# A change to a kernel

A Trainium2 kernel in Tile. Each change is traced through the code before it is run; then its result is given, and at the end why.

## The inputs

From the reference program:

~~~python
D_MODEL = 1024
BATCH = 1
SEQ = 1024
DEPTH = 1
N_META = 16
GRID_W = 64
EXPAND = 2
D_MIX = EXPAND * D_MODEL
GLA_WIDTH = D_MIX // 2
GLA_HEADS = 4
GLA_DV = GLA_WIDTH // GLA_HEADS
GLA_DK = GLA_DV // 2
GLA_KEY_WIDTH = GLA_HEADS * GLA_DK
GLA_GATE_RANK = 16
GLA_TAU = 16.0
GLA_CHUNK = 64
NA_WIDTH = D_MIX - GLA_WIDTH
NA_HEAD_DIM = 64
NA_HEADS = NA_WIDTH // NA_HEAD_DIM
NA_WIN_H_MAX = 8
NA_WIN_W = 16
RMS_EPS = 1e-6
IN_SPLIT_WIDTHS = (GLA_KEY_WIDTH, GLA_KEY_WIDTH, GLA_WIDTH, GLA_GATE_RANK, GLA_GATE_RANK, GLA_WIDTH,
                   NA_WIDTH, NA_WIDTH, NA_WIDTH, NA_WIDTH)
D_IN_PROJ = sum(IN_SPLIT_WIDTHS)
kernel_name = "hybrid_gla_natten_meta_encoder"
_drawn_inputs = setup_inputs
def setup_inputs(seed: int = 0) -> dict:
    key = jax.random.key(seed)
    ks = jax.random.split(key, 16)
    f32 = jnp.float32
    nrm = lambda k, s, sc: jax.random.normal(k, s, f32) * sc
    return {
        "x": nrm(ks[0], (BATCH, SEQ, D_MODEL), 1.0),
        "meta_tokens": nrm(ks[1], (N_META, D_MODEL), 1.0),
        "norm_g": 1.0 + nrm(ks[2], (DEPTH, D_MODEL), 0.02),
        "w_in": nrm(ks[3], (DEPTH, D_MODEL, D_IN_PROJ), D_MODEL ** -0.5),
        "w_decay_fwd": nrm(ks[4], (DEPTH, GLA_GATE_RANK, GLA_KEY_WIDTH), GLA_GATE_RANK ** -0.5),
        "b_decay_fwd": nrm(ks[5], (DEPTH, GLA_KEY_WIDTH), 0.1),
        "w_decay_bwd": nrm(ks[6], (DEPTH, GLA_GATE_RANK, GLA_KEY_WIDTH), GLA_GATE_RANK ** -0.5),
        "b_decay_bwd": nrm(ks[7], (DEPTH, GLA_KEY_WIDTH), 0.1),
        "gla_out_norm_g": 1.0 + nrm(ks[8], (DEPTH, GLA_DV), 0.02),
        "q_norm_g": 1.0 + nrm(ks[9], (DEPTH, NA_HEAD_DIM), 0.02),
        "k_norm_g": 1.0 + nrm(ks[10], (DEPTH, NA_HEAD_DIM), 0.02),
        "rpb": nrm(ks[11], (DEPTH, NA_HEADS, 2 * NA_WIN_H_MAX - 1, 2 * NA_WIN_W - 1), 0.02),
        "meta_bias": nrm(ks[12], (DEPTH, NA_HEADS, N_META), 0.02),
        "w_out": nrm(ks[13], (DEPTH, D_MIX, D_MODEL), D_MIX ** -0.5),
    }
def setup_inputs(seed=0):
    import zlib
    import numpy as np
    out = dict(_drawn_inputs(seed))
    spreads = {}
    factors = {'norm_g': 3.417,
     'b_decay_fwd': 4.758,
     'b_decay_bwd': 4.898,
     'gla_out_norm_g': 7.612,
     'q_norm_g': 8.0,
     'k_norm_g': 8.0,
     'rpb': 8.0,
     'meta_bias': 8.0}
    for name, (base, spread) in spreads.items():
        noise = np.random.default_rng([zlib.crc32(name.encode()), seed]).standard_normal(out[name].shape)
        drawn = base * np.exp(spread * noise) if base else spread * noise
        out[name] = __import__('jax').numpy.asarray(drawn.astype(out[name].dtype))
    for name, factor in factors.items():
        out[name] = (out[name] * factor).astype(out[name].dtype)
    return out
~~~

## The kernel

This version passes the check below. Parts that the changes do not touch are left out, as marked.

~~~python
import heapq
from contextlib import ExitStack
import concourse.bass as bass
import concourse.tile as tile
from concourse import mybir
from concourse._compat import with_exitstack
F32 = mybir.dt.float32
F32R = mybir.dt.float32r
U32 = mybir.dt.uint32
AF = mybir.ActivationFunctionType
OP = mybir.AluOpType
AX = mybir.AxisListType
PSUM = bass.MemoryType.PSUM
DRAM = bass.MemoryType.DRAM
EPS = 1e-6
BIG = 1.0e30
NKB = 8
NPAIR = 8
BLK = 132
MSLOT = 32
START_BLOCK = (0, 1, 3, 5)
NW = 9
class Sched:
    def __init__(self):
        self.pe = 0.0
        self.heap = []
        self.n = 0
        self.filler = None
        self.done = set()
        self.fill = 0.0
    def defer(self, ns, fn):
        state = []
        def once():
            if not state:
                state.append(1)
                fn()
        self.n += 1
        heapq.heappush(self.heap, (self.pe + ns, self.n, once))
        return once
    def adv(self, ns):
        self.pe += ns
        while self.heap and self.heap[0][0] <= self.pe:
            heapq.heappop(self.heap)[2]()
    def flush(self):
        while self.heap:
            heapq.heappop(self.heap)[2]()
    def step_filler(self):
        if self.filler is None:
            return False
        try:
            c = next(self.filler)
        except StopIteration:
            self.filler = None
            return False
        self.adv(c)
        self.fill += c
        return True
    def until(self, key):
        while key not in self.done:
            if not self.step_filler():
                self.flush()
                assert key in self.done, key
# ... lines 63 to 102 left out
):
    nc = tc.nc
    pe, dve, act, pool, sp = nc.tensor, nc.vector, nc.scalar, nc.gpsimd, nc.sync
    S = Sched()
    ctx.enter_context(tc.manual_schedule())
    def f32(ap):
        return ap.bitcast(F32)
    psum = ctx.enter_context(tc.tile_pool(name="psum", bufs=2, space=PSUM))
    dram = ctx.enter_context(tc.tile_pool(name="dram", bufs=1, space=DRAM))
    con = ctx.enter_context(tc.tile_pool(name="con", bufs=1))
    wp = ctx.enter_context(tc.tile_pool(name="wp", bufs=NW))
    shr = ctx.enter_context(tc.tile_pool(name="shr", bufs=4))
    upool_cm = tc.tile_pool(name="upool", bufs=1, side="right")
    upool = upool_cm.__enter__()
    o_scr = dram.tile([16, 128, 1024], F32, name="o_scr")
    v_scr = dram.tile([4, 1024, 256], F32, name="v_scr")
    def ps_tile(tag, name, bufs):
        return psum.tile([128, 512], F32, tag=tag, name=name, bufs=bufs)
    ident = con.tile([128, 128], F32, name="ident")
    epsm = con.tile([128, 8], F32, name="epsm")
    pool.memset(epsm, -0.5)
    gk_t = con.tile([128, 1], F32, name="gk_t")
    qkg_t = con.tile([128, 2], F32, name="qkg_t")
    def rstd(dst, ss, inv_n, eng_n):
        pool.tensor_scalar(dst, ss, inv_n, EPS, OP.mult, OP.add)
        pool.tensor_tensor(dst, dst, epsm[: dst.shape[0], :eng_n], OP.pow)
    pieces = []
    def add_block(key, aps, pack=1):
        pieces.extend((key, i, pack, a) for i, a in enumerate(aps))
# ... lines 132 to 144 left out
    NRAW = 5
    def piece_dma(j):
        if j < len(pieces):
            a = pieces[j][3]
            t = wp.tile([128, 512], F32, tag="raw", name=f"raw{j}", bufs=NRAW)
            sp.dma_start(t[:, : a.shape[1]], a)
            raw[j] = t
    def piece_split(j):
        if j < len(pieces):
            key, i, pack, a = pieces[j]
            n = a.shape[1]
            wh = wp.tile([128, 512], F32R, tag="wh", name=f"wh{j}")
            wl = wp.tile([128, 512], F32R, tag="wl", name=f"wl{j}")
# ... lines 158 to 169 left out
    def pump():
        piece_split(nsplit[0])
        nsplit[0] += 1
    uh = upool.tile([128, NKB, 1024], F32R, name="uh")
    ul = upool.tile([128, NKB, 1024], F32R, name="ul")
    um = upool.tile([128, NKB, 48], F32R, name="um")
    def zt_tile(name, pool_=None):
        if pool_ is not None:
            return pool_.tile([128, 1024], F32, tag="zt2", name=name, bufs=2)
        return shr.tile([128, 1024], F32, tag="zt", name=name, bufs=3)
    gbc = zt_tile("gbc")
    xt = {}
    def x_load(b, q):
        t = zt_tile(f"x{b}")
        if b == 8:
            q.dma_start(t[:16], meta)
        else:
            q.dma_start(t, xp[b])
        xt[b] = t
# ... lines 189 to 191 left out
    for j in range(NRAW):
        piece_dma(j)
    act.dma_start(ident, c_ident)
    act.dma_start(qkg_t, qkg)
    dve.tensor_tensor(gk_t, qkg_t[:, 0:1], qkg_t[:, 1:2], OP.mult)
    dve.tensor_scalar(gk_t, gk_t, 0.125, None, OP.mult)
    pool.memset(f32(um[:, :, 16:32]), 0.0)
    def u_vec(b):
        n = 16 if b == 8 else 128
        t = xt[b]
        j0 = ps_tile("ps", f"j0_{b}", 2)
        j1 = ps_tile("ps", f"j1_{b}", 2)
        st = shr.tile([128, 4], F32, tag="ust", name=f"ust{b}", bufs=2)
        act.activation(j0[:n], t[:n, :512], AF.Square, accum_out=st[:n, 0:1])
        act.activation(j1[:n], t[:n, 512:], AF.Square, accum_out=st[:n, 1:2])
        dve.tensor_tensor(st[:n, 2:3], st[:n, 0:1], st[:n, 1:2], OP.add)
        rstd(st[:n, 3:4], st[:n, 2:3], 1.0 / 1024, 1)
        dve.scalar_tensor_tensor(t[:n], t[:n], st[:n, 3:4], gbc[:n], OP.mult, OP.mult)
    def u_pe(b):
        n = 16 if b == 8 else 128
        t = xt.pop(b)
        for half in range(2):
            pt = ps_tile("pp", f"upt{b}_{half}", 2)
            for kk in range(4):
                k = 4 * half + kk
                pe.transpose(pt[:, kk * n : kk * n + n], t[:n, k * 128 : k * 128 + 128], ident[:n, :n])
            src = pt[:, : 4 * n].rearrange("p (k n) -> p k n", k=4)
            ks = slice(4 * half, 4 * half + 4)
            if b == 8:
                act.activation(um[:, ks, 0:16], src, AF.Copy)
                dve.tensor_tensor(um[:, ks, 32:48], src, f32(um[:, ks, 0:16]), OP.subtract)
            else:
                cs = slice(b * 128, b * 128 + 128)
                act.activation(uh[:, ks, cs], src, AF.Copy)
                dve.tensor_tensor(ul[:, ks, cs], src, f32(uh[:, ks, cs]), OP.subtract)
        S.adv(900)
    def mm3(ps, ah, al, bh, bl, start, stop):
        pe.matmul(ps, ah, bh, start=start, stop=False)
        pe.matmul(ps, ah, bl, start=False, stop=False)
        pe.matmul(ps, al, bh, start=False, stop=stop)
    def natural(key, b, c0, c1, pump_last=False):
        ps = ps_tile("pd", f"pn_{key[0]}{key[1]}_{b}", 2)
        cs = slice(b * 128, b * 128 + 128)
        for k in range(NKB):
            while (key, k) not in split:
                pump()
            wh, wl, last = split[(key, k)]
            mm3(ps[:, : c1 - c0], uh[:, k, cs], ul[:, k, cs], wh[:, c0:c1], wl[:, c0:c1], k == 0, k == NKB - 1)
            if pump_last and last:
                pump()
            yield 3 * (c1 - c0) / 2.4
        return ps
    def transposed(key, half, c0, pump_last=False):
        ps = ps_tile("pd", f"pz_{key[0]}{key[1]}_{c0}_{half}", 2)
        ts = slice(half * 512, half * 512 + 512)
        for k in range(NKB):
            while (key, k) not in split:
                pump()
            wh, wl, last = split[(key, k)]
            ws = slice(c0, c0 + 128)
            mm3(ps, wh[:, ws], wl[:, ws], uh[:, k, ts], ul[:, k, ts], k == 0, k == NKB - 1)
            if pump_last and last:
                pump()
            yield 648
        return ps
    def meta_natural(key, c0, c1):
        ps = ps_tile("pd", f"pm_{key[0]}{key[1]}", 2)
        for k in range(NKB):
            while (key, k) not in split:
                pump()
            wh, wl, last = split[(key, k)]
            pe.matmul(ps[:48, : c1 - c0], um[:, k, :], wh[:, c0:c1], start=k == 0, stop=False)
            pe.matmul(ps[:48, : c1 - c0], um[:, k, :], wl[:, c0:c1], start=False, stop=k == NKB - 1)
            yield 2 * max(107.0, (c1 - c0) / 2.4)
        return ps
    def seq_view(ap):
        return ap.rearrange("p (r b c) -> p b r c", r=16, b=8, c=8)
    zt = {}
    def gate_evac(ps, dst, half):
        act.activation(
            seq_view(dst)[:, 4 * half : 4 * half + 4],
            ps.rearrange("p (b r c) -> p b r c", b=4, r=16, c=8),
            AF.Copy,
        )
    na_stack = ExitStack()
    nap = na_stack.enter_context(tc.tile_pool(name="nap", bufs=1))
    K1 = [nap.tile([128, 9, BLK], F32R, name=f"K1_{a}") for a in range(2)]
    K2 = [nap.tile([128, 9, BLK], F32R, name=f"K2_{a}") for a in range(2)]
    Q2 = [[nap.tile([128, 256], F32R, name=f"Q2_{a}{e}") for e in range(2)] for a in range(2)]
    V0 = nap.tile([128, 8, 128], F32, name="V0")
    V1 = nap.tile([128, 8, 128], F32, name="V1")
    MB = nap.tile([128, 16, 36], F32R, name="MB")
    kmr = nap.tile([128, 36], F32, name="kmr")
    def na_static():
# ... lines 286 to 308 left out
        for lo in (0, 64):
            dve.tensor_copy(MB[lo : lo + 16], mbv[lo : lo + 16])
        mh = shr.tile([128, 1024], F32R, tag="zt", name="mh", bufs=3)
        mhv = mh[:, 0:576].rearrange("p (h m) -> p h m", h=16)
        for lo in (32, 96):
            dve.tensor_copy(mhv[lo : lo + 32], mbv[lo : lo + 32])
            dve.tensor_tensor(MB[lo : lo + 32], mbv[lo : lo + 32], f32(mhv[lo : lo + 32]), OP.subtract)
    nat, vnat, kvm = {}, {}, {}
    def dense_na(p):
        key = ("na", p)
        vn = nap.tile([128, 8, 128], F32, tag="vnat", name=f"vnat{p}")
        vnat[p] = vn
        nat[p] = []
        def tile_evac(ps, b):
            sq = nap.tile([128, 256], F32, tag="sq", name=f"sq{p}_{b}", bufs=2)
            ss = nap.tile([128, 4], F32, tag="ss", name=f"ss{p}_{b}", bufs=2)
            act.activation(sq, ps[:, 0:256], AF.Square)
            act.activation(vn[:, b, :], ps[:, 256:384], AF.Copy)
            dve.tensor_reduce(ss, sq.rearrange("p (a d) -> p a d", a=4), AX.X, OP.add)
            rstd(ss, ss, 1.0 / 64, 4)
            def fin():
                qk = nap.tile([128, 256], F32, tag="nat", name=f"nat{p}_{b}", bufs=12)
                dve.tensor_tensor(
                    qk.rearrange("p (a d) -> p a d", a=4),
                    ps[:, 0:256].rearrange("p (a d) -> p a d", a=4),
                    ss[:, :, None].to_broadcast([128, 4, 64]),
                    OP.mult,
                )
                nat[p].append(qk)
            S.defer(2200, fin)
        for b in range(8):
            if p == 0:
                if b + 1 < 8:
                    u_vec(b + 1)
                if b == 7:
                    na_static()
                    wt_load(0)
                    wt_load(1)
            ps = yield from natural(key, b, 0, 384)
            tile_evac(ps, b)
            if b == 2:
                ps = yield from meta_natural(key, 128, 384)
                kv = nap.tile([16, 256], F32, tag="kvm", name=f"kvm{p}", bufs=1)
                tmp = nap.tile([16, 256], F32, tag="kvt", name=f"kvt{p}", bufs=1)
                sm = nap.tile([16, 2], F32, tag="kvs", name=f"kvs{p}", bufs=1)
                act.activation(tmp, ps[32:48, 0:256], AF.Copy)
                dve.tensor_tensor(kv, ps[0:16, 0:256], tmp, OP.add)
                act.activation(tmp[:, 0:128], kv[:, 0:128], AF.Square)
                dve.tensor_reduce(sm, tmp[:, 0:128].rearrange("p (a d) -> p a d", a=2), AX.X, OP.add)
                rstd(sm, sm, 1.0 / 64, 2)
                def fin_m():
                    dve.tensor_tensor(
                        kv[:, 0:128].rearrange("p (a d) -> p a d", a=2),
                        kv[:, 0:128].rearrange("p (a d) -> p a d", a=2),
                        sm[:, :, None].to_broadcast([16, 2, 64]),
                        OP.mult,
                    )
                S.defer(2200, fin_m)
                kvm[p] = kv
            if p == 0 and b + 1 < 8:
                u_pe(b + 1)
                if b + 3 < 8:
                    x_load(b + 3, sp)
        S.defer(3500, lambda: S.done.add(("nat", p)))
        g = zt_tile(f"ng{p}")
        zt[("ng", p)] = g
        for half in range(2):
            ps = yield from transposed(key, half, 384, pump_last=half == 1)
            gate_evac(ps, g, half)
        act.activation(g, g, AF.Silu)
        yield 0
    def k_prep(p):
        vn, kv = vnat[p], kvm[p]
        sp.dma_start(V0[0:32], vn[0:32])
        sp.dma_start(V0[36:92], vn[32:88])
        sp.dma_start(V1[4:100], vn[32:128])
        for g in range(4):
            for b in (g, g + 4):
                sp.dma_start(V0[32:36, b], kv[4 * g : 4 * g + 4, 128:256])
                sp.dma_start(V1[0:4, b], kv[4 * g : 4 * g + 4, 128:256])
        for b, g in ((2, 3), (7, 0)):
            sp.dma_start(V0[124:128, b], kv[4 * g : 4 * g + 4, 128:256])
            sp.dma_start(V1[100:104, b], kv[4 * g : 4 * g + 4, 128:256])
        pm = ps_tile("pt", f"kmt{p}", 1)
        pe.transpose(pm[:, 0:16], kv[:, 0:128], ident[:16, :16])
        dve.tensor_scalar(
            kmr[:, 0:32].rearrange("p (a m) -> p a m", a=2),
            pm[:, None, 0:16].to_broadcast([128, 2, 16]),
            gk_t, None, OP.mult,
        )
        dve.tensor_scalar(kmr[:, 32:36], pm[:, 0:4], gk_t, None, OP.mult)
        km = kmr.rearrange("p (b m) -> p b m", b=9)
        for a in range(2):
            r = slice(64 * a, 64 * a + 64)
            o = slice(64 - 64 * a, 128 - 64 * a)
            ms = slice(MSLOT, MSLOT + 4)
            dve.tensor_copy(K1[a][r, :, ms], km[r])
            dve.tensor_tensor(K2[a][r, :, ms], km[r], f32(K1[a][r, :, ms]), OP.subtract)
            dve.tensor_copy(K2[a][o, :, ms], f32(MB[o, 2 * p + a]).rearrange("p (b m) -> p b m", b=9))
        yield ("w", 110)
        for hb in range(2):
            pt = ps_tile("pp", f"kt{p}_{hb}", 2)
            for bb in range(4):
                pe.transpose(pt[:, bb * 128 : bb * 128 + 128], nat[p][4 * hb + bb][:, 128:256], ident)
            src = pt.rearrange("p (b t) -> p b t", b=4)
            bs = slice(4 * hb, 4 * hb + 4)
            for a in range(2):
                r = slice(64 * a, 64 * a + 64)
                for d0, s0, n in ((0, 0, 32), (36, 32, 96)):
                    act.activation(K1[a][r, bs, d0 : d0 + n], src[r, :, s0 : s0 + n], AF.Copy, scale=gk_t[r])
                    dve.scalar_tensor_tensor(
                        K2[a][r, bs, d0 : d0 + n], src[r, :, s0 : s0 + n], gk_t[r],
                        f32(K1[a][r, bs, d0 : d0 + n]), OP.mult, OP.subtract,
                    )
                o = slice(64 - 64 * a, 128 - 64 * a)
                e0, e1 = 4 * hb, 4 * hb + 4 + hb
                pool.tensor_scalar(K1[a][o, e0:e1], f32(K1[a][r, e0:e1]), 1.0, 0.0, OP.mult, OP.add)
            yield ("w", 430)
    Q1 = {}
    def q_prep(p, i):
        pt = ps_tile("pt", f"qt{p}_{i}", 1)
        for bb in range(2):
            pe.transpose(pt[:, bb * 128 : bb * 128 + 128], nat[p][2 * i + bb][:, 0:128], ident)
        src = pt[:, 0:256].rearrange("p (b r c) -> p b r c", b=2, r=16, c=8)
        def v(ap):
            return ap.rearrange("p (r b c) -> p b r c", r=16, b=2, c=8)
        for a in range(2):
            r = slice(64 * a, 64 * a + 64)
            o = slice(64 - 64 * a, 128 - 64 * a)
            q2 = Q2[a][i % 2]
            q1 = nap.tile([128, 256], F32R, tag=f"Q1_{a}", name=f"Q1_{p}{a}{i}", bufs=2)
            act.activation(v(q2[r]), src[r], AF.Copy)
            dve.tensor_tensor(v(q1[o]), src[r], v(f32(q2[r])), OP.subtract)
            if i == 0:
                dve.tensor_copy(q1[r], f32(q2[r]))
            else:
                pool.tensor_scalar(q1[r], f32(q2[r]), 1.0, 0.0, OP.mult, OP.add)
            Q1[a] = (q1, q2)
    wt = {}
    def wt_load(head):
        if head < 16:
            t = nap.tile([128, 808], F32, tag="wt", name=f"wt{head}", bufs=3)
            sp.dma_start(t, wtab[head])
            wt[head] = t
    def chunks(i, R):
        w = 92 if R == 0 else 100
        if i in (0, 3):
            tail = 128 if R == 0 else 104
            return [(0, w), (w, w), (2 * w, tail)]
        return [(c * w, w) for c in range(4)]
    def qk(p, i, R, a):
        sb = START_BLOCK[i]
        w, k0 = (92, 0) if R == 0 else (100, 32)
        ps = ps_tile("ps", f"s{p}{i}{R}{a}", 2)
        q1, q2 = Q1[a]
        qs = slice(R * 128, R * 128 + 128)
        dst = ps[:, 0 : 4 * w].rearrange("p (b t) -> p b t", b=4)
        pe.matmul(dst, q1[:, qs], K1[a][:, sb : sb + 4, k0 : k0 + w], start=True, stop=False)
        pe.matmul(dst, q2[:, qs], K2[a][:, sb : sb + 4, k0 : k0 + w], start=False, stop=True)
        return ps
    NAT_NS = 8 * 3 * NKB * 160.0 + 2 * NKB * 107.0
    GATE_NS = 2 * NKB * 648.0
    GLA_NS = 4 * NKB * 648.0 + NKB * 214.0 + 2 * NKB * 120.0 + 8 * 3 * NKB * 120.0
    def attn(p):
        yield ("need", ("nat", p))
        yield from k_prep(p)
        q_prep(p, 0)
        yield ("w", 220)
        yield ("gap", 5500)
        units = [(i, R) for i in range(4) for R in range(2)]
        prev = None
        po = {}
        f0 = S.fill
        f1 = (p + 1) * (NAT_NS + GATE_NS) + (NAT_NS if p < 7 else GLA_NS - 9000.0)
        def softmax(u):
            i, R = u
            n = sum(chunks(i, R)[-1])
            mx = nap.tile([128, 4], F32, tag="mx", name=f"mx{p}{i}{R}", bufs=2)
            sm = nap.tile([128, 4], F32, tag="sm", name=f"sm{p}{i}{R}", bufs=2)
            Ps, norms = [], []
            for a in range(2):
                ps = qk(p, i, R, a)
                P = nap.tile([128, 400], F32, tag="P", name=f"P{p}{i}{R}{a}", bufs=4)
                off = (92 if i == 0 else 0) if R == 0 else 404 + (100 if i == 0 else 0)
                dve.tensor_tensor_reduce(
                    P[:, :n], ps[:, :n], wt[2 * p + a][:, off : off + n],
                    1.0, -3.0e38, OP.add, OP.max, mx[:, a : a + 1],
                )
                dve.tensor_scalar(mx[:, 2 + a : 3 + a], mx[:, a : a + 1], -1.0, None, OP.mult)
                act.activation(P[:, :n], P[:, :n], AF.Exp, bias=mx[:, 2 + a : 3 + a], accum_out=sm[:, a : a + 1])
                Ps.append(P)
            def norm(a):
                dve.reciprocal(sm[:, 2 + a : 3 + a], sm[:, a : a + 1])
                r = sm[:, 2 + a : 3 + a]
                if a == 0:
                    dve.tensor_scalar(Ps[a][:, :n], Ps[a][:, :n], r, None, OP.mult)
                else:
                    pool.tensor_scalar(Ps[a][:, :n], Ps[a][:, :n], r, 0.0, OP.mult, OP.add)
            return Ps, [S.defer(1500, lambda: norm(0)), S.defer(2100, lambda: norm(1))]
        def transposes(u, Ps, norm):
            i, R = u
            ch = chunks(i, R)
            PT = []
            for a in range(2):
                norm[a]()
                pp = ps_tile("pp", f"pp{p}{i}{R}{a}", 2)
                for c, (c0, w) in enumerate(ch):
                    pe.transpose(pp[:w, c * 128 : c * 128 + 128], Ps[a][:, c0 : c0 + w], ident)
                t = nap.tile([128, 512], F32, tag="PT", name=f"PT{p}{i}{R}{a}", bufs=3)
                w = ch[0][1]
                act.activation(t[:w, 0:256], pp[:w, 0:256], AF.Copy)
                w = ch[2][1]
                e = 128 * len(ch)
                dve.tensor_copy(t[:w, 256:e], pp[:w, 256:e])
                PT.append(t)
            return PT
        def pv(u, PT):
            i, R = u
            ch = chunks(i, R)
            if i % 2 == 0 and R == 0:
                po[0] = ps_tile("po", f"po{p}{i}", 1)
            u4 = (i % 2) * 2 + R
            V = V0 if R == 0 else V1
            for c, (c0, w) in enumerate(ch):
                for a in range(2):
                    pe.matmul(
                        po[0][64 * a : 64 * a + 64, u4 * 128 : u4 * 128 + 128],
                        V[:w, START_BLOCK[i] + c, 64 * a : 64 * a + 64],
                        PT[a][:w, c * 128 : c * 128 + 128],
                        start=c == 0, stop=c == len(ch) - 1,
                    )
            if u4 == 3:
                i0 = i - 1
                g = zt[("ng", p)]
                gv = g.rearrange("p (r i c) -> p i r c", r=16, i=4, c=16)[:, i0 : i0 + 2]
                dve.tensor_tensor(gv, po[0].rearrange("p (i r c) -> p i r c", i=2, r=16, c=16), gv, OP.mult)
                if i == 3:
                    sp.dma_start(o_scr[8 + p], g)
        for s in range(len(units) + 1):
            PT = None
            if prev is not None:
                PT = transposes(*prev)
# ... lines 551 to 574 left out
    G = {}
    def dense_gz(h):
        key = ("gz", h)
        q = zt_tile(f"gq{h}", gpool[0] if h % 2 else None)
        k = zt_tile(f"gk{h}", gpool[0] if h % 2 else None)
        for half in range(2):
# ... lines 581 to 585 left out
        ps = ps_tile("pd", f"pkm{h}", 2)
        for kk in range(NKB):
            wh, wl, _ = split[(key, kk)]
            pe.matmul(ps[:, 0:48], wh[:, 128:256], um[:, kk, :], start=kk == 0, stop=False)
            pe.matmul(ps[:, 0:16], wl[:, 128:256], um[:, kk, 0:16], start=False, stop=kk == NKB - 1)
            yield 214
        km = shr.tile([128, 32], F32, tag="gkm", name=f"gkm{h}", bufs=2)
        act.activation(km[:, 16:32], ps[:, 32:48], AF.Copy)
        dve.tensor_tensor(km[:, 0:16], ps[:, 0:16], km[:, 16:32], OP.add)
        kmT_g[h] = km
        for half in range(2):
            ps = yield from transposed(key, half, 128, pump_last=half == 1)
            gate_evac(ps, k, half)
        gz[h] = (q, k)
        S.done.add(("gz", h))
        yield 0
    rst = shr.tile([128, 9, 32], F32, tag="rst", name="rst", bufs=1)
    def r_prep():
        RS = G["RS"]
        pool.memset(f32(RS[96:128]), 0.0)
        for b in range(9):
            n = 16 if b == 8 else 128
            pt = ps_tile("pt", f"rt{b}", 1)
            pe.transpose(pt[:32, :n], rst[:n, b], ident[:n, :n])
            if b == 8:
                d = [RS[32 * j : 32 * j + 32, 1024:1040] for j in range(3)]
                s = pt[:32, :16]
            else:
                d = [seq_view(RS[32 * j : 32 * j + 32, 0:1024])[:, b] for j in range(3)]
                s = pt[:32, :128].rearrange("p (r c) -> p r c", r=16)
            act.activation(d[0], s, AF.Copy)
            dve.tensor_tensor(d[1], s, f32(d[0]), OP.subtract)
            act.activation(d[2], s, AF.Copy)
            yield ("w", 107)
            yield ("gap", 800)
    def gv_tile(h, name):
        if h == 0:
            return nap.tile([128, 256], F32, tag="nat", name=name, bufs=12)
        return gpool[0].tile([128, 256], F32, tag="gvst", name=name, bufs=2)
    def dense_gv(h):
        key = ("gv", h)
        n = 288 if h == 0 else 256
        for b in range(8):
            ps = yield from natural(key, b, 0, n, pump_last=b == 7)
            vt = gv_tile(h, f"gvst{h}_{b}")
            act.activation(vt, ps[:, :256], AF.Copy)
            if h == 0:
                act.activation(rst[:, b], ps[:, 256:288], AF.Copy)
            sp.dma_start(v_scr[h].rearrange("(r b c) d -> b r c d", r=16, b=8, c=8)[b], vt)
            if b == 2:
                ps = yield from meta_natural(key, 0, n)
                vm = shr.tile([16, 256], F32, tag="gvm", name=f"gvm{h}", bufs=2)
                tmp = gv_tile(h, f"gvt{h}")
                act.activation(tmp[:16], ps[32:48, :256], AF.Copy)
                dve.tensor_tensor(vm, ps[0:16, :256], tmp[:16], OP.add)
                vm_g[h] = vm
                if h == 0:
                    act.activation(rst[0:16, 8], ps[32:48, 256:288], AF.Copy)
                    dve.tensor_tensor(rst[0:16, 8], ps[0:16, 256:288], rst[0:16, 8], OP.add)
        S.defer(1600, lambda: S.done.add(("gv", h)))
        yield 0
    def dense_gg(h):
        key = ("gg", h)
        g = gpool[0].tile([128, 2, 1024], F32, tag="gt", name=f"gt{h}")
        for f in range(2):
            for half in range(2):
                ps = yield from transposed(key, half, 128 * f, pump_last=f == 1 and half == 1)
                gate_evac(ps, g[:, f], half)
        act.activation(g, g, AF.Silu)
        gts[h] = g
        S.done.add(("gg", h))
        yield 0
    def gla_static():
        gp = gpool[0]
        G["wd"] = [gp.tile([128, 512], F32R, name=f"wd{d}") for d in range(2)]
        G["RS"] = gp.tile([128, 1040], F32R, name="RS")
        G["bd"] = gp.tile([128, 2, 4], F32, name="bd")
        G["gn"] = gp.tile([128, 256], F32, name="gn")
        G["tri"] = gp.tile([128, 2, 128], F32, name="tri")
        G["ones"] = gp.tile([128, 128], F32, name="ones")
        G["wst"] = []
        for d in range(2):
            st = gp.tile([128, 1024], F32, tag="ga", name=f"wdst{d}", bufs=2)
# ... lines 669 to 675 left out
    def wd_prep():
        for d in range(2):
            st, w = G["wst"][d], G["wd"][d]
            pool.memset(f32(w[96:128]), 0.0)
            dve.tensor_copy(w[0:96], st[0:96, 0:512])
            dve.tensor_copy(st[64:96, 512:1024], f32(w[64:96]))
            dve.tensor_tensor(w[64:96], st[64:96, 0:512], st[64:96, 512:1024], OP.subtract)
    T16 = 1.0 / 16.0
    GG_NS = 4 * NKB * 648.0
    SEG_NS = [GG_NS + GLA_NS] * 3 + [GG_NS + 2 * 16 * 4 * 648.0]
    def gla(h):
# ... lines 687 to 690 left out
        km, vm = kmT_g[h], vm_g[h]
        RS, wd, bd, ones = G["RS"], G["wd"], G["bd"], G["ones"]
        v = gp.tile([128, 8, 256], F32, tag="v", name=f"v{h}")
        sp.dma_start(v, v_scr[h].rearrange("(n p) d -> p n d", p=128))
        hs = slice(h * 128, h * 128 + 128)
        Qs, Ks, cs, am = [None, None], [None, None], [None, None], [None, None]
        mt = gp.tile([128, 64], F32, tag="mt", name=f"mt{h}")
        ma, mm_, mg = mt[:, 0:16], mt[:, 16:32], mt[:, 32:48]
        def logsig(ps, d, a, m, n):
            act.activation(a, ps[:, :n], AF.Abs, bias=bd[:, d, h : h + 1])
            dve.tensor_scalar(m, ps[:, :n], bd[:, d, h : h + 1], 0.0, OP.add, OP.min)
        def decay_pe(d):
            a = gp.tile([128, 1024], F32, tag="ga", name=f"ga{h}{d}", bufs=2)
            m = gp.tile([128, 1024], F32, tag="gm", name=f"gm{h}{d}", bufs=2)
            am[d] = (a, m)
            for half in range(2):
                ps = ps_tile(("pp", "ps")[d], f"pdec{h}{d}{half}", 2)
                es = slice(half * 512, half * 512 + 512)
                pe.matmul(ps, wd[d][:, hs], RS[:, es], start=True, stop=True)
                logsig(ps, d, a[:, es], m[:, es], 512)
            act.activation(a, a, AF.Exp, scale=-1.0)
            act.activation(a, a, AF.Ln, bias=1.0)
        def decay_scan(d):
            a, m = am[d]
            dve.tensor_tensor(m, m, a, OP.subtract)
            for n in range(8):
                ns = slice(n * 128, n * 128 + 128)
                s_in, s_out = m[:, ns], a[:, ns]
                if d == 1:
                    s_in, s_out = s_in[:, ::-1], s_out[:, ::-1]
                dve.tensor_tensor_scan(s_out, ones, s_in, 0.0, OP.mult, OP.add)
            av = a.rearrange("p (n t) -> p n t", n=8)
            mv = m.rearrange("p (n t) -> p n t", n=8)
            mid, last = (63, 127) if d == 0 else (64, 0)
            dve.tensor_tensor(mv, av, av[:, :, mid : mid + 1].to_broadcast([128, 8, 128]), OP.subtract)
            c = gp.tile([128, 8], F32, tag=f"c{d}", name=f"c{h}{d}")
            dve.tensor_copy(c, av[:, :, mid])
            if d == 0:
                dve.tensor_tensor(c[:, 1:8], c[:, 1:8], mv[:, 0:7, last], OP.add)
            else:
                dve.tensor_tensor(c[:, 0:7], c[:, 0:7], mv[:, 1:8, last], OP.add)
            Qs[d], Ks[d], cs[d] = a, m, c
        def decay_exp(d):
            act.activation(cs[d], cs[d], AF.Exp, scale=T16)
            act.activation(Qs[d], Ks[d], AF.Exp, scale=T16)
            act.activation(Ks[d], Ks[d], AF.Exp, scale=-T16)
        def decay_mul(d):
            dve.tensor_tensor(Ks[d], Ks[d], k, OP.mult)
            pool.tensor_tensor(Qs[d], Qs[d], q, OP.mult)
        pm = ps_tile("pt", f"pdm{h}", 1)
        pe.matmul(pm[:, 0:16], wd[0][:, hs], RS[:, 1024:1040], start=True, stop=True)
        decay_pe(1)
        logsig(pm, 0, ma, mm_, 16)
        decay_pe(0)
        act.activation(ma, ma, AF.Exp, scale=-1.0)
        act.activation(ma, ma, AF.Ln, bias=1.0)
        yield ("w", 970)
        yield ("gap", 3500)
        decay_scan(1)
        yield ("gap", 3500)
        decay_exp(1)
        decay_scan(0)
        dve.tensor_tensor(mm_, mm_, ma, OP.subtract)
        dve.tensor_tensor_scan(mg, ones[:, 0:16], mm_, 0.0, OP.mult, OP.add)
        dve.tensor_scalar(mt[:, 48:49], mg[:, 15:16], T16, None, OP.mult)
        yield ("gap", 2500)
        decay_mul(1)
        yield ("gap", 1500)
        act.activation(ma, mg, AF.Exp, scale=-T16, bias=mt[:, 48:49])
        decay_exp(0)
        yield ("gap", 500)
        dve.tensor_tensor(ma, ma, km[:, 0:16], OP.mult)
        sf0 = gp.tile([128, 256], F32, tag="tf", name=f"sm{h}", bufs=2)
        SB = gp.tile([128, 8, 256], F32, tag="SB", name=f"SB{h}")
        def state(d, n):
            ns = slice(n * 128, n * 128 + 128)
            pt = ps_tile("pt", f"pk{h}{d}{n}", 1)
            pe.transpose(pt[:, 0:128], Ks[d][:, ns], ident)
            kn = gp.tile([128, 128], F32, tag="kn", name=f"kn{h}{d}{n}", bufs=3)
            act.activation(kn, pt[:, 0:128], AF.Copy)
            def u():
                ps = ps_tile("pp", f"pu{h}{d}{n}", 2)
                pe.matmul(ps[:, 0:256], kn, v[:, n], start=True, stop=True)
                return ps
            return u
        nxt = state(1, 7)
        yield ("w", 107)
        for n in range(7, 0, -1):
# ... lines 779 to 784 left out
            if n < 7:
                T = gp.tile([128, 256], F32, tag="tb", name=f"tb{h}{n}", bufs=2)
# ... lines 787 to 790 left out
            if n == 6:
                pt = ps_tile("pt", f"pkt{h}", 1)
                pe.transpose(pt[:16, 0:128], ma, ident)
                kn_m = gp.tile([16, 128], F32, tag="kmn", name=f"kmn{h}")
# ... lines 795 to 798 left out
                ps = ps_tile("ps", f"pum{h}", 2)
# ... lines 800 to 802 left out
        SF = sf0
# ... lines 804 to 806 left out
        def post(n, po):
            st = gp.tile([128, 2], F32, tag="post", name=f"post{h}{n}", bufs=2)
            on = gp.tile([128, 256], F32, tag="on", name=f"on{h}{n}", bufs=2)
            act.activation(on, po[:, 0:256], AF.Square, accum_out=st[:, 0:1])
            rstd(st[:, 1:2], st[:, 0:1], 1.0 / 256, 1)
            def p1():
                dve.scalar_tensor_tensor(on, po[:, 0:256], st[:, 1:2], G["gn"], OP.mult, OP.mult)
            def p2():
                f1()
                pt = ps_tile("pt", f"po{h}{n}t", 1)
                for f in range(2):
                    pe.transpose(pt[:, f * 128 : f * 128 + 128], on[:, f * 128 : f * 128 + 128], ident)
                og = gp.tile([128, 2, 128], F32, tag="og", name=f"og{h}{n}", bufs=2)
                dve.tensor_tensor(
                    og, pt[:, 0:256].rearrange("p (f t) -> p f t", f=2), gt[:, :, n * 128 : n * 128 + 128], OP.mult
                )
                sp.dma_start(o_scr[2 * h : 2 * h + 2, :, n * 128 : n * 128 + 128].rearrange("f p t -> p f t"), og)
# ... lines 824 to 826 left out
        for n in range(8):
            ns = slice(n * 128, n * 128 + 128)
            u = state(0, n) if n < 7 else None
            pa = ps_tile("ps", f"pa{h}{n}", 2)
            for d in range(2):
                pe.matmul(pa[:, d * 128 : d * 128 + 128], Ks[d][:, ns], Qs[d][:, ns], start=True, stop=True)
            at = gp.tile([128, 128], F32, tag="at", name=f"at{h}{n}", bufs=2)
# ... lines 834 to 842 left out
            if u is not None:
                ps = u()
                T = gp.tile([128, 256], F32, tag="tb", name=f"tf{h}{n}", bufs=2)
                dve.tensor_tensor(T, ps[:, 0:256], SF, OP.add)
                SF = gp.tile([128, 256], F32, tag="tf", name=f"sf{h}{n}", bufs=2)
# ... lines 848 to 856 left out
    def out_proj():
        steps = [(g, n) for g in (2, 3, 0, 1) for n in range(8)]
        ld, oh, ol = {}, {}, {}
        def load(j):
            if j < len(steps):
                g, n = steps[j]
                t = gpool[0].tile([128, 4, 128], F32, tag="oin", name=f"oin{g}_{n}", bufs=3)
                sp.dma_start(t, o_scr[4 * g : 4 * g + 4, :, n * 128 : n * 128 + 128].rearrange("f p t -> p f t"))
                ld[j] = t
        def x_in(n):
            if n < 8:
                sp.dma_start(acc[:, n], x[n * 128 : n * 128 + 128])
        def halves(j):
            if j < len(steps):
                g, n = steps[j]
                t = ld.pop(j)
                o = shr.tile([128, 2, 4, 128], F32R, tag="zt", name=f"oh{g}_{n}", bufs=3)
                oh[j], ol[j] = o[:, 0], o[:, 1]
                act.activation(oh[j], t, AF.Copy)
                dve.tensor_tensor(ol[j], t, f32(oh[j]), OP.subtract)
# ... lines 877 to 880 left out
        acc = ostack.enter_context(tc.tile_pool(name="op", bufs=1, side="right")).tile([128, 8, 1024], F32, name="acc")
# ... lines 882 to 889 left out
                ps = ps_tile("pd", f"pout{g}_{n}_{f}", 2)
# ... lines 891 to 908 left out
    for _ in range(NW):
# ... lines 910 to 912 left out
    def fill_na():
        for p in range(NPAIR):
            yield from dense_na(p)
        yield from dense_gz(0)
        yield from dense_gv(0)
    S.filler = fill_na()
# ... lines 919 to 924 left out
    gpool[0] = gstack.enter_context(tc.tile_pool(name="gp", bufs=1))
    gla_static()
    def fill_gla():
        for h in range(4):
            yield from dense_gg(h)
            if h < 3:
                yield from dense_gz(h + 1)
                yield from dense_gv(h + 1)
        yield from out_proj()
    S.fill = 0.0
    S.filler = fill_gla()
# ... lines 936 to 945 left out
_INS = [
# ... lines 947 to 949 left out
def _layout(i):
# ... lines 951 to 953 left out
    L = {}
# ... lines 955 to 966 left out
    def pack(t):
        return t.reshape(4, 2, 128, 256).transpose(0, 2, 1, 3).reshape(4, 128, 512)
# ... lines 969 to 981 left out
    L["qkg"] = np.stack([np.tile(a[n][0], 2) for n in ("q_norm_g", "k_norm_g")], axis=1)
# ... lines 983 to 986 left out
    for rows, lead, tail in ((list(range(4)) + [None] + list(range(4, 11)), 0, 36), (list(range(-4, 8)), 1, 4)):
# ... lines 988 to 1002 left out
    grp = np.concatenate([np.arange(16), np.arange(16), np.arange(4)])
    L["mbias"] = np.tile(a["meta_bias"][0][:, grp].reshape(1, 576), (128, 1))
# ... lines 1005 to 1035 left out
def kernel(**inputs):
# ... lines 1037 to 1042 left out
    for name in _INS:
        arr = _np.ascontiguousarray(lay[name])
        arrays[f"in_{name}_dram"] = arr
        args.append(nc.dram_tensor(f"in_{name}_dram", arr.shape, mybir.dt.from_np(arr.dtype), kind="ExternalInput").ap())
    args.append(nc.dram_tensor("out_0_dram", (1024, 1024), F32, kind="ExternalOutput").ap())
# ... lines 1048 to 1052 left out
~~~

## The check

Each version is built for the chip and then run in the instruction-level simulator with its race detector on. The run must end, and the outputs must be finite and agree with the reference within bounds. A version can fail by a data race, a semaphore race, a deadlock, NaN or inf, wrong values, a read of memory that it has not written, or a refusal by the build. The simulator fills memory that was never written with NaN and refuses most reads of bytes that still belong to an earlier tile. Tile gives a tile its slot at its first write; tiles of one tag take their slots in the order in which the code first writes them, while other ready work may be reordered; a deadlock over slots is found when the kernel is built. The race detector takes semaphore waits and drains, with what follows from them, as order. Queue order serves between TensorE's matmuls and transposes, except in the row-tile case below; on another engine it does not order a compute instruction's write after an earlier compute instruction's read, whatever the distance. It also counts as data races, when nothing orders them, two engines on one PSUM bank and 32-partition quadrant, reads included; two matmuls from different row tiles of one tiling mode into one bank and quadrant; and two Pool instructions in which different Q7 cores both read or both write the same 16 partitions, the cores being counted from each operand's start partition. A wait on an engine's compute instruction covers its earlier compute instructions. Most reads of SBUF or PSUM bytes last written under another tensor's name are refused, padding included.

## Change 1, to the kernel above

~~~diff
--- before.py
+++ after.py
@@ -210,20 +210,21 @@
     def u_pe(b):
         n = 16 if b == 8 else 128
         t = xt.pop(b)
+        if b == 8:
+            hi, lo, ts = um, um, (slice(0, 16), slice(32, 48))
+        else:
+            hi, lo, ts = uh, ul, (slice(b * 128, b * 128 + 128),) * 2
+        src = []
         for half in range(2):
             pt = ps_tile("pp", f"upt{b}_{half}", 2)
             for kk in range(4):
                 k = 4 * half + kk
                 pe.transpose(pt[:, kk * n : kk * n + n], t[:n, k * 128 : k * 128 + 128], ident[:n, :n])
-            src = pt[:, : 4 * n].rearrange("p (k n) -> p k n", k=4)
+            src.append(pt[:, : 4 * n].rearrange("p (k n) -> p k n", k=4))
+            act.activation(hi[:, 4 * half : 4 * half + 4, ts[0]], src[half], AF.Copy)
+        for half in range(2):
             ks = slice(4 * half, 4 * half + 4)
-            if b == 8:
-                act.activation(um[:, ks, 0:16], src, AF.Copy)
-                dve.tensor_tensor(um[:, ks, 32:48], src, f32(um[:, ks, 0:16]), OP.subtract)
-            else:
-                cs = slice(b * 128, b * 128 + 128)
-                act.activation(uh[:, ks, cs], src, AF.Copy)
-                dve.tensor_tensor(ul[:, ks, cs], src, f32(uh[:, ks, cs]), OP.subtract)
+            dve.tensor_tensor(lo[:, ks, ts[1]], src[half], f32(hi[:, ks, ts[0]]), OP.subtract)
         S.adv(900)
     def mm3(ps, ah, al, bh, bl, start, stop):
         pe.matmul(ps, ah, bh, start=start, stop=False)
@@ -255,14 +256,13 @@
             yield 648
         return ps
     def meta_natural(key, c0, c1):
-        ps = ps_tile("pd", f"pm_{key[0]}{key[1]}", 2)
+        ps = ps_tile("pt", f"pm_{key[0]}{key[1]}", 1)
         for k in range(NKB):
             while (key, k) not in split:
                 pump()
             wh, wl, last = split[(key, k)]
             pe.matmul(ps[:48, : c1 - c0], um[:, k, :], wh[:, c0:c1], start=k == 0, stop=False)
             pe.matmul(ps[:48, : c1 - c0], um[:, k, :], wl[:, c0:c1], start=False, stop=k == NKB - 1)
-            yield 2 * max(107.0, (c1 - c0) / 2.4)
         return ps
     def seq_view(ap):
         return ap.rearrange("p (r b c) -> p b r c", r=16, b=8, c=8)
@@ -335,7 +335,7 @@
                     OP.mult,
                 )
                 nat[p].append(qk)
-            S.defer(2200, fin)
+            S.defer(1800, fin)
         for b in range(8):
             if p == 0:
                 if b + 1 < 8:
@@ -347,7 +347,7 @@
             ps = yield from natural(key, b, 0, 384)
             tile_evac(ps, b)
             if b == 2:
-                ps = yield from meta_natural(key, 128, 384)
+                ps = meta_natural(key, 128, 384)
                 kv = nap.tile([16, 256], F32, tag="kvm", name=f"kvm{p}", bufs=1)
                 tmp = nap.tile([16, 256], F32, tag="kvt", name=f"kvt{p}", bufs=1)
                 sm = nap.tile([16, 2], F32, tag="kvs", name=f"kvs{p}", bufs=1)
@@ -364,7 +364,9 @@
                         OP.mult,
                     )
                 S.defer(2200, fin_m)
+                sp.dma_start(vm_scr[p], kv[:, 128:256])
                 kvm[p] = kv
+                yield 2 * NKB * 107.0
             if p == 0 and b + 1 < 8:
                 u_pe(b + 1)
                 if b + 3 < 8:
@@ -377,20 +379,32 @@
             gate_evac(ps, g, half)
         act.activation(g, g, AF.Silu)
         yield 0
-    def k_prep(p):
-        vn, kv = vnat[p], kvm[p]
+    vm_scr = dram.tile([NPAIR, 16, 128], F32, name="vm_scr")
+    def v_load(p):
+        vn = vnat[p]
         sp.dma_start(V0[0:32], vn[0:32])
         sp.dma_start(V0[36:92], vn[32:88])
         sp.dma_start(V1[4:100], vn[32:128])
-        for g in range(4):
-            for b in (g, g + 4):
-                sp.dma_start(V0[32:36, b], kv[4 * g : 4 * g + 4, 128:256])
-                sp.dma_start(V1[0:4, b], kv[4 * g : 4 * g + 4, 128:256])
+        vm = vm_scr[p]
+        grp = vm.rearrange("(g m) d -> m g d", g=4)
+        for half in range(2):
+            bs = slice(4 * half, 4 * half + 4)
+            sp.dma_start(V0[32:36, bs], grp)
+            sp.dma_start(V1[0:4, bs], grp)
         for b, g in ((2, 3), (7, 0)):
-            sp.dma_start(V0[124:128, b], kv[4 * g : 4 * g + 4, 128:256])
-            sp.dma_start(V1[100:104, b], kv[4 * g : 4 * g + 4, 128:256])
+            sp.dma_start(V0[124:128, b], vm[4 * g : 4 * g + 4])
+            sp.dma_start(V1[100:104, b], vm[4 * g : 4 * g + 4])
+    def k_prep(p):
+        kv = kvm[p]
         pm = ps_tile("pt", f"kmt{p}", 1)
         pe.transpose(pm[:, 0:16], kv[:, 0:128], ident[:16, :16])
+        srcs = []
+        for hb in range(2):
+            pt = ps_tile("pp", f"kt{p}_{hb}", 2)
+            for bb in range(4):
+                pe.transpose(pt[:, bb * 128 : bb * 128 + 128], nat[p][4 * hb + bb][:, 128:256], ident)
+            srcs.append(pt.rearrange("p (b t) -> p b t", b=4))
+        yield ("w", 970)
         dve.tensor_scalar(
             kmr[:, 0:32].rearrange("p (a m) -> p a m", a=2),
             pm[:, None, 0:16].to_broadcast([128, 2, 16]),
@@ -398,32 +412,31 @@
         )
         dve.tensor_scalar(kmr[:, 32:36], pm[:, 0:4], gk_t, None, OP.mult)
         km = kmr.rearrange("p (b m) -> p b m", b=9)
+        ms = slice(MSLOT, MSLOT + 4)
+        parts = ((0, 0, 32), (36, 32, 96))
+        rows = (slice(0, 64), slice(64, 128))
+        for hb in range(2):
+            bs = slice(4 * hb, 4 * hb + 4)
+            for a in range(2):
+                r = rows[a]
+                for d0, s0, n in parts:
+                    act.activation(K1[a][r, bs, d0 : d0 + n], srcs[hb][r, :, s0 : s0 + n], AF.Copy, scale=gk_t[r])
         for a in range(2):
-            r = slice(64 * a, 64 * a + 64)
-            o = slice(64 - 64 * a, 128 - 64 * a)
-            ms = slice(MSLOT, MSLOT + 4)
+            r, o = rows[a], rows[1 - a]
             dve.tensor_copy(K1[a][r, :, ms], km[r])
             dve.tensor_tensor(K2[a][r, :, ms], km[r], f32(K1[a][r, :, ms]), OP.subtract)
             dve.tensor_copy(K2[a][o, :, ms], f32(MB[o, 2 * p + a]).rearrange("p (b m) -> p b m", b=9))
-        yield ("w", 110)
         for hb in range(2):
-            pt = ps_tile("pp", f"kt{p}_{hb}", 2)
-            for bb in range(4):
-                pe.transpose(pt[:, bb * 128 : bb * 128 + 128], nat[p][4 * hb + bb][:, 128:256], ident)
-            src = pt.rearrange("p (b t) -> p b t", b=4)
             bs = slice(4 * hb, 4 * hb + 4)
+            e1 = 4 * hb + 4 + hb
             for a in range(2):
-                r = slice(64 * a, 64 * a + 64)
-                for d0, s0, n in ((0, 0, 32), (36, 32, 96)):
-                    act.activation(K1[a][r, bs, d0 : d0 + n], src[r, :, s0 : s0 + n], AF.Copy, scale=gk_t[r])
+                r, o = rows[a], rows[1 - a]
+                for d0, s0, n in parts:
                     dve.scalar_tensor_tensor(
-                        K2[a][r, bs, d0 : d0 + n], src[r, :, s0 : s0 + n], gk_t[r],
+                        K2[a][r, bs, d0 : d0 + n], srcs[hb][r, :, s0 : s0 + n], gk_t[r],
                         f32(K1[a][r, bs, d0 : d0 + n]), OP.mult, OP.subtract,
                     )
-                o = slice(64 - 64 * a, 128 - 64 * a)
-                e0, e1 = 4 * hb, 4 * hb + 4 + hb
-                pool.tensor_scalar(K1[a][o, e0:e1], f32(K1[a][r, e0:e1]), 1.0, 0.0, OP.mult, OP.add)
-            yield ("w", 430)
+                pool.tensor_scalar(K1[a][o, 4 * hb : e1], f32(K1[a][r, 4 * hb : e1]), 1.0, 0.0, OP.mult, OP.add)
     Q1 = {}
     def q_prep(p, i):
         pt = ps_tile("pt", f"qt{p}_{i}", 1)
@@ -471,10 +484,11 @@
     GLA_NS = 4 * NKB * 648.0 + NKB * 214.0 + 2 * NKB * 120.0 + 8 * 3 * NKB * 120.0
     def attn(p):
         yield ("need", ("nat", p))
-        yield from k_prep(p)
         q_prep(p, 0)
         yield ("w", 220)
-        yield ("gap", 5500)
+        yield from k_prep(p)
+        S.defer(1500, lambda: v_load(p))
+        yield ("gap", 5000)
         units = [(i, R) for i in range(4) for R in range(2)]
         prev = None
         po = {}
@@ -515,11 +529,13 @@
                 for c, (c0, w) in enumerate(ch):
                     pe.transpose(pp[:w, c * 128 : c * 128 + 128], Ps[a][:, c0 : c0 + w], ident)
                 t = nap.tile([128, 512], F32, tag="PT", name=f"PT{p}{i}{R}{a}", bufs=3)
-                w = ch[0][1]
-                act.activation(t[:w, 0:256], pp[:w, 0:256], AF.Copy)
-                w = ch[2][1]
-                e = 128 * len(ch)
-                dve.tensor_copy(t[:w, 256:e], pp[:w, 256:e])
+                w, e = ch[0][1], 128 * len(ch)
+                parts = [(w, 0, e)] if ch[-1][1] == w else [(w, 0, 256), (ch[2][1], 256, e)]
+                for w, e0, e1 in parts:
+                    if a == 0:
+                        act.activation(t[:w, e0:e1], pp[:w, e0:e1], AF.Copy)
+                    else:
+                        dve.tensor_copy(t[:w, e0:e1], pp[:w, e0:e1])
                 PT.append(t)
             return PT
         def pv(u, PT):
@@ -603,21 +619,23 @@
     def r_prep():
         RS = G["RS"]
         pool.memset(f32(RS[96:128]), 0.0)
+        pts = []
         for b in range(9):
             n = 16 if b == 8 else 128
-            pt = ps_tile("pt", f"rt{b}", 1)
-            pe.transpose(pt[:32, :n], rst[:n, b], ident[:n, :n])
-            if b == 8:
-                d = [RS[32 * j : 32 * j + 32, 1024:1040] for j in range(3)]
-                s = pt[:32, :16]
-            else:
-                d = [seq_view(RS[32 * j : 32 * j + 32, 0:1024])[:, b] for j in range(3)]
-                s = pt[:32, :128].rearrange("p (r c) -> p r c", r=16)
-            act.activation(d[0], s, AF.Copy)
-            dve.tensor_tensor(d[1], s, f32(d[0]), OP.subtract)
-            act.activation(d[2], s, AF.Copy)
-            yield ("w", 107)
-            yield ("gap", 800)
+            if b % 4 == 0:
+                pts.append(ps_tile(("ps", "pp", "pt")[b // 4], f"rt{b}", 1 if b == 8 else 2))
+            pe.transpose(pts[-1][:32, b % 4 * 128 : b % 4 * 128 + n], rst[:n, b], ident[:n, :n])
+        yield ("w", 970)
+        def dst(j, q):
+            rows = RS[32 * j : 32 * j + 32]
+            return rows[:, 1024:1040] if q == 2 else seq_view(rows[:, 0:1024])[:, 4 * q : 4 * q + 4]
+        src = [pts[q][:32].rearrange("p (b r c) -> p b r c", b=4, r=16) for q in range(2)] + [pts[2][:32, :16]]
+        for j in (0, 2):
+            for q in range(3):
+                act.activation(dst(j, q), src[q], AF.Copy)
+        for q in range(3):
+            dve.tensor_tensor(dst(1, q), src[q], f32(dst(0, q)), OP.subtract)
+        yield ("gap", 2500)
     def gv_tile(h, name):
         if h == 0:
             return nap.tile([128, 256], F32, tag="nat", name=name, bufs=12)
@@ -633,7 +651,7 @@
                 act.activation(rst[:, b], ps[:, 256:288], AF.Copy)
             sp.dma_start(v_scr[h].rearrange("(r b c) d -> b r c d", r=16, b=8, c=8)[b], vt)
             if b == 2:
-                ps = yield from meta_natural(key, 0, n)
+                ps = meta_natural(key, 0, n)
                 vm = shr.tile([16, 256], F32, tag="gvm", name=f"gvm{h}", bufs=2)
                 tmp = gv_tile(h, f"gvt{h}")
                 act.activation(tmp[:16], ps[32:48, :256], AF.Copy)
@@ -642,6 +660,7 @@
                 if h == 0:
                     act.activation(rst[0:16, 8], ps[32:48, 256:288], AF.Copy)
                     dve.tensor_tensor(rst[0:16, 8], ps[0:16, 256:288], rst[0:16, 8], OP.add)
+                yield 2 * NKB * 120.0
         S.defer(1600, lambda: S.done.add(("gv", h)))
         yield 0
     def dense_gg(h):
@@ -708,6 +727,7 @@
                 es = slice(half * 512, half * 512 + 512)
                 pe.matmul(ps, wd[d][:, hs], RS[:, es], start=True, stop=True)
                 logsig(ps, d, a[:, es], m[:, es], 512)
+        def decay_ln(a):
             act.activation(a, a, AF.Exp, scale=-1.0)
             act.activation(a, a, AF.Ln, bias=1.0)
         def decay_scan(d):
@@ -737,13 +757,15 @@
         def decay_mul(d):
             dve.tensor_tensor(Ks[d], Ks[d], k, OP.mult)
             pool.tensor_tensor(Qs[d], Qs[d], q, OP.mult)
+        act.preload_act_table_set("natural_log_exp_and_others")
         pm = ps_tile("pt", f"pdm{h}", 1)
         pe.matmul(pm[:, 0:16], wd[0][:, hs], RS[:, 1024:1040], start=True, stop=True)
         decay_pe(1)
+        decay_ln(am[1][0])
         logsig(pm, 0, ma, mm_, 16)
         decay_pe(0)
-        act.activation(ma, ma, AF.Exp, scale=-1.0)
-        act.activation(ma, ma, AF.Ln, bias=1.0)
+        decay_ln(am[0][0])
+        decay_ln(ma)
         yield ("w", 970)
         yield ("gap", 3500)
         decay_scan(1)
~~~

### Trace

1. Hunks in order.
- `u_pe`: both halves' transposes and ACT copies come first, then both DVE subtractions. It holds two `pp` banks and touches `uh`/`ul`/`um`.
- `meta_natural`: tag `pd` (2) becomes `pt` (1), and its `yield` goes, so it is a plain function.
- `fin` is deferred 1800 instead of 2200.
- `dense_na`: direct call, a DMA of `kv[:, 128:256]` into the new DRAM tile `vm_scr`, one yield of `2 * NKB * 107.0`.
- `v_load` is split from `k_prep`, and meta V rows come from `vm_scr`.
- `k_prep`: nine transposes, `("w", 970)`, then ACT, DVE and Pool work.
- `attn`: `q_prep` first, `v_load` deferred 1500, gap 5000.
- `transposes`: evacuation split by `a`.
- `r_prep`: three banks (`ps`, `pp`, `pt`), batched copies.
- `dense_gv`: direct meta call.
- `gla`: `decay_ln` factored out, plus a table preload.

2. `u_pe`, b=1: `ts` is (128:256, 128:256). Half 0 writes `upt1_0` at columns 0, 128, 256, 384, then ACT fills `uh[:, 0:4, 128:256]`. Half 1 does likewise for 4:8. DVE then reads `src[0]`, `src[1]`. Two `pp` buffers cover both held tiles, and no third is requested before DVE's reads. For b=8, n=16 gives `pt[:, :64]`, hi is `um` 0:16 and lo is `um` 32:48, with the middle 16:32 zeroed by the Pool memset. Same bytes as before.

3. Does the direct meta call return a tile? The only `yield` is deleted, so `return ps` is an ordinary return, and both callers dropped `yield from`. With `while (key, k) not in split`, the splits already exist after `natural(key, 2, ...)`. Output is `ps[:48, :256]` or 288 columns, inside 512 fp32. PSUM tags still total ps 2 + pp 2 + pd 2 + pt 1 + po 1 = 8 banks.

4. Can the single `pt` bank cycle? Filler now uses it, so any attention-side `pt` tile held across a filler step is dangerous: meta's DVE add could sit ahead of the held tile's DVE read. Holders: `qt` is read inside `q_prep`; `pdm` is read by `logsig` before any yield; `state` evacuates at once; `p2` reads at once. `kmt` and `rt8` are held across `("w", 970)`. `run` is left out. The figures attached to "w" are PE work (110 for one transpose, 430 for four, 970 for nine), while "gap" is the request for other work, so "w" reads as `S.adv`, which only pops deferred calls. Near `k_prep` those are `fin`, `fin_m` and the nat marker, none of which takes `pt`. The filler's own tile is read by `tmp` and `kv` (or `vm`, `rst`) before its next yield. Nothing printed forms a cycle; the unseen n == 6 lines in `gla` are not judged.

5. `vm_scr`: is it bound and written before it is read? It is created in the body before `S.filler = fill_na()`. In p=0, b=2, `kv` [16,256] is written by DVE over all columns, then `sp.dma_start(vm_scr[p], kv[:, 128:256])` writes [16,128]. `fin_m` later rewrites only 0:128, other bytes. `v_load(0)` reads `vm_scr[0]` after ("nat", 0); Tile tracks the DRAM tile and supplies the completion wait the Trainium skill's DMA page requires between a write and a dependent read. Each p has its own row.

6. V layout. Before, block b in (g, g+4) took tokens 4g..4g+3. Now `"(g m) d -> m g d"` with g=4 gives element (m, g) = token 4g+m, and `V0[32:36, 0:4]` then `4:8` receive g = 0..3. Match. The extra rows 124:128 and 100:104 use `vm[12:16]` for b=2 and `vm[0:4]` for b=7, as before. The SBUF side steps partitions only in dim 0.

7. Does the deferral of `v_load` cross a reuse? Two edges matter. First, `pv(p)` must be emitted later: `gap` 5000 follows the defer of 1500, and filler remains even at p=7 (gate 7, `dense_gz(0)`, `dense_gv(0)`), so `adv` pops it there. Second, `vnat` has one buffer and `dense_na(p+1)` writes it after its first natural. Pacing ends attn(p-1) near p*(NAT+GATE)+NAT, the end of nat(p). From there stand 10368 ns of gate plus 8*480 = 3840 ns, 14208 in all; the marker takes 3500, then 1190 of own work, then 1500. `v_load` comes first with room. NAT_NS still equals 8 naturals plus 1712, which the new yield delivers.

8. `fin` at 1800: the next natural lasts 3840, so it lands before `pd` comes round again, and `nat[p]` stays in b order. The marker at 3500 still follows b=7's `fin`.

9. `k_prep` data. `pm` plus `kt0`, `kt1`: one `pt`, two `pp`. ACT fills K1 columns 0:32 and 36:132 for blocks 0:4, 4:8; DVE fills slot 32:36 for 9 blocks; K2 then subtracts the rounded K1. Pool copies `K1[a][o, 0:4]` and `[4:9]` after both writers are emitted. Operands are unchanged in form: one PSUM input, `gk_t[r]` on the same rows. Pool never touches PSUM. Per operand, the Q7 core mapping matches the earlier pairs. Reads of one bank by ACT then DVE are serialized by Tile's bank tracking.

10. `q_prep(p, 0)` before `k_prep`: it reads `nat[p][0]`, `[1]`, present, and writes Q1/Q2 after attn(p-1)'s last `qk`. No K dependence.

11. `transposes`. i=1, R=0: four chunks of 92, so one part (92, 0, 512). i=0, R=0: (92, 0, 256) and (128, 256, 384). i=3, R=1: (100, 0, 256), (104, 256, 384). Every row `pv` reads is written, by one engine per tile.

12. `r_prep`: b=0..3 into the `ps` tile, 4..7 `pp`, 8 `pt`; offsets `b % 4 * 128`. `dst(j, q)` is blocks 4q..4q+3 as [32,4,16,8], and src has the same shape; q=2 is 16 columns. j=0 and 2 are ACT copies, j=1 the remainder against `dst(0, q)`. Rows 0:96 filled, 96:128 memset. Partition starts 0, 32, 64 as before. The three source banks are fully written over the columns used: 512, 512, 16.

13. `decay_ln`: `am[1][0]` is set in `decay_pe(1)` before use, likewise d=0, and `ma` after `logsig`. Every exp/ln pair runs once. The preload names a set which the Trainium skill's activation page lists with both exp and ln; the same page calls cheap Abs filler in every set. Whether the builder checks more about that call is not shown.

14. Weighing: no printed line gives a race, a stale read or a value change. The riskiest new access is `meta_natural` taking the lone `pt` bank beside `kmt` held over `("w", 970)`; it closes on `meta_natural` having no yield and its readers following at once, with "w" as pure advance. Residual doubt lies in the left-out `run` and the preload call. The forecast is a pass.

Verdict before the run: it passes the check (chance of passing: 80 in 100).

### Result

The version passed the check.

## Why change 1 passed

A near version deadlocked:

~~~text
DeadlockException: Deadlock detected!
Tile pk005_8301 (needed by I-8302, InstMatmult from kernel.py::790) is waiting for a slot of tag 'pt' of pool 'psum' (bufs=1); all of that tag's slots are held by pm_gv1_8284.
If the tiles on a line above must be live at the same time, raise bufs= for their tag or give some of them another tag.
  line 1070, in kernel: with tile.TileContext(nc) as tc:
~~~

From that version to this one:

~~~diff
--- before.py
+++ after.py
@@ -349,5 +349,4 @@
             if b == 2:
                 ps = meta_natural(key, 128, 384)
-                yield 2 * NKB * 107.0
                 kv = nap.tile([16, 256], F32, tag="kvm", name=f"kvm{p}", bufs=1)
                 tmp = nap.tile([16, 256], F32, tag="kvt", name=f"kvt{p}", bufs=1)
@@ -368,4 +367,5 @@
                 sp.dma_start(vm_scr[p], kv[:, 128:256])
                 kvm[p] = kv
+                yield 2 * NKB * 107.0
             if p == 0 and b + 1 < 8:
                 u_pe(b + 1)
@@ -653,5 +653,4 @@
             if b == 2:
                 ps = meta_natural(key, 0, n)
-                yield 2 * NKB * 120.0
                 vm = shr.tile([16, 256], F32, tag="gvm", name=f"gvm{h}", bufs=2)
                 tmp = gv_tile(h, f"gvt{h}")
@@ -662,4 +661,5 @@
                     act.activation(rst[0:16, 8], ps[32:48, 256:288], AF.Copy)
                     dve.tensor_tensor(rst[0:16, 8], ps[0:16, 256:288], rst[0:16, 8], OP.add)
+                yield 2 * NKB * 120.0
         S.defer(1600, lambda: S.done.add(("gv", h)))
         yield 0
~~~

The weak place is the single `pt` bank. Change 1 moves the tile of `meta_natural` from `pd` (two slots, used by dense work) to `pt` (one slot, used by attention and GLA). What keeps it right is that `meta_natural` has no `yield`, and in both callers the `yield` stands after the last reader of `ps`: after `kv` in `dense_na`, after `vm` and the `rst` lines in `dense_gv`.

In the near version `yield 2 * NKB * 120.0` came straight after `ps = meta_natural(key, 0, n)`. The message shows `pm_gv1_8284` holding the only slot while `pk005_8301`, the tile of `state(0, 5)` for h=0, waits. That step's `act.activation(kn, pt[:, 0:128], AF.Copy)` is emitted before `act.activation(tmp[:16], ps[32:48, :256], AF.Copy)`. Likely cycle, since the message names only the two tiles: the transpose needs the slot, the slot needs the later ACT read, and that read stands behind the `kn` copy in the order kept by `tc.manual_schedule()`.

The deciding rule, from the code and the message: under `tc.manual_schedule()`, a one-slot tile must have its readers emitted before other code writes a new tile of its tag and puts work that depends on that new tile ahead of one of those readers on its engine. In the kernel before the change, the `pd` tag kept meta tiles away from `pt`. The `dense_na` yield had the same fault pattern; no message names it.

The trace in hindsight. The forecast was right. Step 4 decided it: the filler's own `pt` tile "is read by `tmp` and `kv` (or `vm`, `rst`) before its next yield", which is exactly the ordering the near version lacked. Recounted: 8 banks; 2 * 8 * 648 = 10368; 8 * 480 = 3840; sum 14208; and 3500 + 1190 + 1500 = 6190 before `v_load`. Step 4 rested on a guess that ("w", 970) is pure advance, because `run` is left out, and step 7 took its pacing from left-out lines of `attn`. The pass settles that the held `kmt` and `rt8` tiles form no cycle, and that the builder accepts `preload_act_table_set`. The run on a chip: not run.

To carry over. When a tile moves to a one-slot tag shared between interleaved generators, check that every reader is emitted before the next `yield` or deferred call that can request that tag.
